# A change to a kernel

A Trainium2 kernel in raw Bass. Each change is traced through the code before it is run; then its result is given, and at the end why.

## The inputs

From the reference program:

~~~python
D_MODEL = 1024
BATCH = 1
SEQ = 512
DEPTH = 2
GRID_W = 64
CTX_LEN = 256
MIX_W = D_MODEL
DA_HEAD_DIM = 64
DA_W = MIX_W // 2
DA_HEADS = DA_W // (2 * DA_HEAD_DIM)
FN_W = MIX_W - DA_W
FN_GROUPS = 4
FN_GW = FN_W // FN_GROUPS
Q_BLOCK = 128
ROPE_THETA = 10000.0
ROPE_AXIS_DIM = DA_HEAD_DIM // 2
HY_FILTER_EMB = 33
HY_FILTER_HIDDEN = 64
HY_DECAY_TARGET = 1e-2
HY_FAST_DECAY = 0.3
HY_SLOW_DECAY = 1.5
FFN_HIDDEN = ((8 * D_MODEL // 3 + 127) // 128) * 128
N_MOD = 6
LN_EPS = 1e-5
F32 = jnp.float32
N_MIXERS = 2
N_HEADS = 8
HEAD_DIM = D_MODEL // N_HEADS
CHUNK = 64
N_GROUPS = 4
EXPERTS_PER_GROUP = 8
N_EXPERTS = N_GROUPS * EXPERTS_PER_GROUP
TOP_K = 2
D_EXPERT = D_MODEL // 2
MOE_BLOCK = 128
EPS = 1e-6
_drawn_inputs = setup_inputs
def setup_inputs(seed=0):
    out = dict(first_inputs(seed))
    for name, value in second_inputs(seed + 1).items():
        if name != "x":
            out[name + "_2"] = value
    return out
def setup_inputs(seed=0):
    import zlib
    import numpy as np
    out = dict(_drawn_inputs(seed))
    spreads = {}
    factors = {'ffn_conv_b': 3.782,
     'da_lam_q2': 2.94,
     'da_subln_g': 8.0,
     'hy_conv_b': 3.182,
     'hy_f_b1': 3.11,
     'hy_f_freq': 4.501,
     'ctx_2': 3.297,
     'c_ctx_2': 4.459,
     'onorm_a_2': 3.862}
    for name, (base, spread) in spreads.items():
        noise = np.random.default_rng([zlib.crc32(name.encode()), seed]).standard_normal(out[name].shape)
        drawn = base * np.exp(spread * noise) if base else spread * noise
        out[name] = jnp.asarray(drawn.astype(out[name].dtype))
    for name, factor in factors.items():
        out[name] = (out[name] * factor).astype(out[name].dtype)
    return out
~~~

## The kernel

This version passes the check below. Parts that the changes do not touch are left out, as marked.

~~~python
import math
from contextlib import ExitStack
import numpy as np
import concourse.bass as bass
from concourse import mybir
F32 = mybir.dt.float32
F32R = mybir.dt.float32r
I32 = mybir.dt.int32
U32 = mybir.dt.uint32
ALU = mybir.AluOpType
ACT = mybir.ActivationFunctionType
AX = mybir.AxisListType
ds = bass.ds
P = 128
D = 1024
KD = D // P
T = 512
TC = 256
# ... lines 19 to 25 left out
NT = T // P
NTC = TC // P
NTA = NT + NTC
KEYS = TC + T
# ... lines 30 to 33 left out
GRID_W = 64
# ... lines 35 to 56 left out
def _const_layout():
    at = 0
    for name, n in (("ident", P), ("ones", P), ("one_over_d", P), ("one_over_p", P), ("swap", P),
# ... lines 60 to 65 left out
def _constants():
# ... lines 67 to 71 left out
    put("ident", j == i)
    put("ones", 1.0)
    put("one_over_d", 1.0 / D)
# ... lines 75 to 108 left out
    out = {"const": c, "masks": masks, "rope": rope, "fm_cs": cs, "fm_l": fl, "hy_fwd": fwd,
           "hy_back": back, "hy_z": z, "hy_decay": decay}
    return {k: np.ascontiguousarray(v, dtype=np.float32) for k, v in out.items()}
class Core:
# ... lines 113 to 115 left out
        parts = (("fixed", 0, RING0), ("ring", RING0, W0), ("work", W0, ARENA))
# ... lines 117 to 119 left out
        self.ps = stack.enter_context(nc.psum_tensor("psum", [P, 8, 512], F32))
# ... lines 121 to 130 left out
    def shared(self, name, n):
        if name not in self.kept:
            self.kept[name] = [self.sem(name), 0]
        s, base = self.kept[name]
        self.kept[name][1] += n
        return s, base
# ... lines 137 to 142 left out
    def view(self, at, *dims):
        n = int(np.prod(dims))
        v = self.columns(at, n)
        if len(dims) == 1:
            return v
        names = "abcde"[:len(dims)]
        return v.rearrange(f"p ({' '.join(names)}) -> p {' '.join(names)}", **dict(zip(names[:-1], dims[:-1])))
# ... lines 150 to 153 left out
    def pair(self, bank, n):
        return self.ps.rearrange("p b n -> p (b n)")[:, 512 * bank:512 * bank + n]
    def const(self, name):
        a, n = _CONST_COLS[name]
        return self.columns(CONST0 + a, n)
# ... lines 159 to 179 left out
    def load_slab(self, sp, n):
        if n >= SLOTS:
            sp.wait_ge(self.slab_out[n % SLOTS], n // SLOTS)
        for (off, dims), src in self.slabs[n][0]:
            sp.dma_start(self.view(RING0 + (n % SLOTS) * SLOT + off, *dims), src)\
# ... lines 185 to 201 left out
class Stage:
    def __init__(self, core):
        self.c = core
    def tensor(self, pe): pass
    def scalar(self, act): pass
    def vector(self, dve): pass
    def gpsimd(self, pool): pass
    def sync(self, sp): pass
class Load(Stage):
# ... lines 211 to 213 left out
    def scalar(self, act):
        c, d = self.c, self.c.d
        act.dma_start(c.view(CONST0, NCONST), d["const"]).then_inc(self.loaded, 16)
# ... lines 217 to 233 left out
class Modulation(Stage):
    def __init__(self, core, layer, w, bias, cond, cond_ctx, acc=None, slabs=(0, 12)):
# ... lines 236 to 238 left out
        self.first, self.slabs = slabs[0], slabs[1] - slabs[0]
# ... lines 240 to 271 left out
    def tensor_slab(self, pe, s):
        c = self.c
        q = self.before(s)
        for i, (_, col) in enumerate(self.jobs[s]):
            pe.wait_ge(self.summed, self.base + q + i + 1)
            for j in range(4):
                ins = pe.matmul(c.ps[:, 7, col + j:col + j + 1], c.view(self.acc + 512 * ((q + i) % 4) + 128 * j, P),
                                c.const("ones")[:, 0:1], start=True, stop=True)
# ... lines 280 to 308 left out
        dve.tensor_tensor(v, v, self.c.pars(gain), ALU.mult)
class Norm(Stage):
    def __init__(self, core, src, dst, tokens, centre, scale, shift, scratch=None, after=None):
        super().__init__(core)
        self.scratch = W0 if scratch is None else scratch
# ... lines 314 to 329 stand in the diff
        self.next, self.first = stage, first
    def wait_tile(self, eng, k):
        if self.after:
            eng.wait_ge(self.tiles, self.after.tiles0 + k + 1)
    def early(self, pe, k):
        if self.centre:
            self.mean_tile(pe, k)
        else:
            self.var_tile(pe, k)
    def mean_tile(self, pe, k):
        self.wait_tile(pe, k)
        ins = pe.matmul(self.c.ps[:, 0, 0:self.t], self.c.const("one_over_d"), self.src[:, k, :],
                        start=(k == 0), stop=(k == KD - 1))
# ... lines 343 to 354 stand in the diff
        c = self.c
        began = self.after is not None and self.after.leads
        if self.centre and not began:
            for k in range(KD):
                self.mean_tile(pe, k)
# ... lines 360 to 387 stand in the diff
        return k if self.first else KD + k
    def square(self, act, k):
        if not self.centre:
            self.wait_tile(act, k)
        src = self.dst if self.centre else self.src
        act.activation(self.c.view(self.scratch + 512 * k, self.t), src[:, k, :], ACT.Square).then_inc(self.act, 1)
    def scalar(self, act):
        c, t = self.c, self.t
        if self.next and self.first:
            self.next.open_units(act)
        for k in range(KD):
            if self.centre:
                act.wait_ge(self.dve, self.dve0 + k + 1)
# ... lines 401 to 408 stand in the diff
            v = self.dst[:, k, :]
            if self.shift is None:
                ins = act.activation(v, v, ACT.Copy, scale=self.scale(k))
            else:
                ins = act.activation(v, v, ACT.Identity, scale=self.scale(k), bias=self.shift(k))
            ins.then_inc(self.tiles, 1)
            if self.next:
                act.wait_ge(self.tiles, self.tiles0 + k + 1)
                self.next.parts.lift(act, self.part(k))
    leads = False
UNITS = 3
# ... lines 420 to 423 left out
def three(c, pe, out, w_high, w_low, x_high, x_low, start, stop):
    for i, (w, x) in enumerate(((w_high, x_high), (w_high, x_low), (w_low, x_high))):
        ins = pe.matmul(out, c.rounded(w), c.rounded(x), start=(start and i == 0), stop=(stop and i == 2))
    return ins
class Parts:
    def __init__(self, core, src, src_high, count, units):
        self.c = core
        self.src = [(v[:, k, :], h[:, k, :]) for v, h in zip(src, src_high) for k in range(KD)]
        self.units = units
        self.raised, self.raised0 = core.shared("parts_raised", len(self.src))
        self.cut, self.cut0 = core.shared("parts_cut", len(self.src) + 1)
        self.made, self.made0 = core.shared("parts_high", count)
        self.low, self.low0 = core.shared("parts_low", count - 1)
    def unit_high(self, u):
        return self.units[u % len(self.units)]
    def open_high(self, act, first, second):
        high(self.c, act, self.unit_high(0), first).then_inc(self.made, 1)
        high(self.c, act, self.unit_high(1), second).then_inc(self.made, 1)
    def lift(self, act, q):
        v, v_high = self.src[q]
        high(self.c, act, v_high, v).then_inc(self.raised, 1)
    def open_low(self, dve, first):
        dve.wait_ge(self.made, self.made0 + 1)
        low(self.c, dve, first, self.unit_high(0)).then_inc(self.cut, 1)
    def lower(self, dve, q):
        v, v_high = self.src[q]
        dve.wait_ge(self.raised, self.raised0 + q + 1)
        low(self.c, dve, v, v_high).then_inc(self.cut, 1)
    def make_high(self, act, u, w, full, done):
        if full:
            act.wait_ge(full, done)
        high(self.c, act, self.unit_high(u), w).then_inc(self.made, 1)
    def make_low(self, pool, u, w):
        pool.wait_ge(self.made, self.made0 + u + 1)
        low(self.c, pool, w, self.unit_high(u)).then_inc(self.low, 1)
    def ready(self, pe, u):
        if u == 0:
            pe.wait_ge(self.cut, self.cut0 + 1)
        else:
# ... lines 463 to 468 stand in the diff
            if u == 0:
                self.ready_source(pe, k)
            x, x_high = self.src[k]
            ins = three(self.c, pe, out, self.unit_high(u)[:, k, :], w[:, k, :], x_high, x, k == 0, k == KD - 1)
        return ins
def unit_ring(core, at, n):
    return [core.view(at + KD * P * u, KD, P) for u in range(n)]
class Project(Stage):
    def __init__(self, core, w, src, gate, keep, room):
# ... lines 478 to 482 left out
        self.full, self.base = core.shared("tile_full", KD)
        self.parts = Parts(core, [src], [core.view(room, KD, T)], KD, unit_ring(core, room + KD * T, UNITS))
    def unit(self, m):
        return self.c.slot(self.n[m // 4], KD, 512)[:, :, P * (m % 4):P * (m % 4) + P]
    def tensor(self, pe):
        c = self.c
        for m in range(KD):
            self.parts.product(pe, c.ps[:, m, :], m, self.unit(m)).then_inc(self.full, 1)
# ... lines 491 to 496 left out
    def scalar(self, act):
        c = self.c
        c.arrived(act, self.n[0])
        self.parts.open_high(act, self.unit(0), self.unit(1))
        for k in range(KD):
            self.parts.lift(act, k)
        self.parts.make_high(act, 2, self.unit(2), None, 0)
        for m in range(UNITS, KD):
            if m == 4:
                c.arrived(act, self.n[1])
            self.parts.make_high(act, m, self.unit(m), self.full, self.base + m - UNITS + 1)
            if not self.norm.centre and m > UNITS:
                self.norm.square(act, m - UNITS - 1)
    def vector(self, dve):
        c = self.c
        self.parts.open_low(dve, self.unit(0))
        for k in range(KD):
            self.parts.lower(dve, k)
        for m in range(1, UNITS):
            self.parts.make_low(dve, m, self.unit(m))
# ... lines 517 to 519 left out
        for m in range(KD):
            if m + UNITS < KD:
                self.parts.make_low(dve, m + UNITS, self.unit(m + UNITS))
            dve.wait_ge(self.full, self.base + m + 1)
            dve.scalar_tensor_tensor(out=c.x[:, m, :], in0=c.ps[:, m, :], scalar=self.gate(m),
                                     in1=c.x[:, m, :], op0=ALU.mult, op1=ALU.add).then_inc(self.tiles, 1)
A_Q = W0
A_K = A_Q + HEADS * T
# ... lines 528 to 536 left out
A_MIX = H0
A_HIGH = A_P + 4 * T
A_UNIT = A_HIGH + KD * T
class AttentionIn(Stage):
    BESIDE = [2, 5, 8, 12, 14, 17, 19, 20]
    def __init__(self, core, side):
# ... lines 543 to 554 left out
        self.full, self.base = core.shared("tile_full", len(self.tiles))
        self.free, self.freed = core.shared("tile_used", len(self.tiles))
        self.h_high, self.hc_high = core.view(A_HIGH, KD, T), core.view(A_V + 512 * NTC, KD, TC)
        self.v_high = core.view(A_UNIT, KD, 512)
        self.parts = Parts(core, [core.h, core.hc], [self.h_high, self.hc_high], 16, unit_ring(core, A_UNIT, 4))
    def unit(self, u):
        w = self.c.slot(self.n["qkfv"[u // 4]], KD, 512)
        if u >= 12:
            return w[:, 2 * (u - 12):2 * (u - 12) + 2, :].rearrange("p k n -> p (k n)")
# ... lines 564 to 569 stand in the diff
    def tensor(self, pe):
        c = self.c
        def swap(r):
            pe.wait_ge(self.rope_in, r + 1)
            pe.matmul(c.ps[:, 4 + r % 2, :], c.const("swap"), c.view(A_RAW + 512 * (r % 2), T),
                      start=True, stop=True).then_inc(self.swapped, 1)
        for i, (kind, m) in enumerate(self.tiles):
# ... lines 577 to 580 left out
            if kind == "v":
                hi, lo, cols = ((self.hc_high, c.hc, slice(P * m, P * m + P)) if m < NTC else
                                (self.h_high, c.h, slice(P * (m - NTC), P * (m - NTC) + P)))
                for k in range(KD):
                    if m == 0 and k % 2 == 0:
                        self.parts.ready(pe, 12 + k // 2)
                    ins = three(c, pe, ps, hi[:, k, cols], lo[:, k, cols], self.v_high[:, k, :], w[:, k, :],
                                k == 0, k == KD - 1)
            else:
                u = {"q": 0, "k": 4, "kc": 4, "f": 8}[kind] + m
                x_high, x, n = (self.hc_high, c.hc, TC) if kind == "kc" else (self.h_high, c.h, T)
                self.parts.ready(pe, u)
                for k in range(KD):
                    if i == 0:
                        self.parts.ready_source(pe, k)
                    if (kind, m) == ("kc", 0):
                        self.parts.ready_source(pe, KD + k)
                    ins = three(c, pe, ps[:, 0:n], self.unit_high(u)[:, k, :], self.unit(u)[:, k, :],
                                x_high[:, k, :], x[:, k, :], k == 0, k == KD - 1)
            ins.then_inc(self.full, 1)
# ... lines 601 to 608 left out
    def gpsimd(self, pool):
        for u in range(1, 16):
            w, w_high = self.unit(u), self.unit_high(u)
            pool.wait_ge(self.parts.made, self.parts.made0 + u + 1)
            low(self.c, pool, w, w_high).then_inc(self.parts.low, 1)
    def scalar(self, act):
# ... lines 615 to 619 left out
        for u in range(2, 16):
            if u in (4, 8, 12):
                c.arrived(act, self.n["qkfv"[u // 4]])
            if u >= 4:
                act.wait_ge(self.full, self.base + (u - 4 if u < 8 else u) + 1)
            high(c, act, self.unit_high(u), self.unit(u)).then_inc(self.parts.made, 1)
    def vector(self, dve):
# ... lines 627 to 629 left out
        def rotate(r):
            m = r % 4
            dst = c.view(A_Q + T * m, T) if r < 4 else c.view(A_K + KEYS * m + TC, T)
# ... lines 633 to 635 left out
            dve.tensor_tensor(dst, c.view(A_RAW + 512 * (r % 2), T), cos, ALU.mult)
            dve.drain()
            dve.tensor_tensor(dst, dst, tmp, ALU.add)
        for i, (kind, m) in enumerate(self.tiles):
            dve.wait_ge(self.full, self.base + i + 1)
# ... lines 641 to 646 left out
            elif kind == "kc":
                dve.tensor_copy(c.view(A_K + KEYS * m, TC), ps[:, 0:TC]).then_inc(self.free, 1)
            elif kind == "v":
# ... lines 650 to 657 left out
class Attention(Stage):
# ... lines 659 to 700 left out
    def tensor(self, pe):
        c = self.c
        pe.wait_ge(self.lam_prod, 1)
        pe.matmul(c.ps[:, 7, 0:2], c.const("ones")[0:64, :], self.lamp[0:64, :], start=True, stop=True)\
# ... lines 705 to 707 left out
        for h in range(HEADS):
            for t in range(NT):
# ... lines 710 to 715 left out
                for kt in range(NTA):
                    ins = pe.transpose(c.ps[:, 4 + kt // 4, P * (kt % 4):P * (kt % 4) + P],
                                       self.e(i, 0)[:, P * kt:P * kt + P], c.const("ident"))
# ... lines 719 to 727 left out
            pe.matmul(c.ps[:, 7, :], c.const("one_over_p"), c.view(A_TMP, T), start=True, stop=True)\
                .then_inc(self.ms, 1)
    def scalar(self, act):
# ... lines 731 to 734 left out
        for h in range(HEADS):
# ... lines 736 to 747 left out
            act.activation(c.view(A_TMP + T, T), c.ps[:, 7, :], ACT.Sqrt, bias=c.eps(0)).then_inc(self.std, 1)
    def vector(self, dve):
# ... lines 750 to 760 left out
        for h in range(HEADS):
            for t in range(NT):
                i = NT * h + t
                dve.wait_ge(self.exp, i + 1)
                dve.reciprocal(self.sm, self.sm)
# ... lines 766 to 778 left out
            dve.reciprocal(rstd, rstd)
            dve.drain()
            dst = c.view(A_MIX + T * h, T)
            dve.tensor_tensor(dst, c.ps[:, 6, :], rstd, ALU.mult)
            dve.drain()
            dve.tensor_scalar(dst, dst, self.gain, None, ALU.mult).then_inc(self.out_used, 1)
class FourierMix(Stage):
    def __init__(self, core):
        super().__init__(core)
        self.table, self.full, self.free, self.done = (core.sem("fm_" + n) for n in ("table", "full", "free", "done"))
# ... lines 789 to 794 left out
    def tensor(self, pe):
        c = self.c
        pe.wait_ge(self.table, 32)
        for i in range(16):
# ... lines 799 to 801 left out
            pe.matmul(c.ps[:, i % 4, 0:256], c.view(A_F + T * g + P * t, P), self.cs, start=True, stop=True)\
                .then_inc(self.full, 1)
# ... lines 804 to 810 left out
    def vector(self, dve):
        c = self.c
        for i in range(16):
            g, t = i // NT, i % NT
            dve.wait_ge(self.full, i + 1)
# ... lines 816 to 819 left out
F_ACT = W0
# ... lines 821 to 829 left out
class FfnIn(Stage):
    def __init__(self, core, i, side):
# ... lines 832 to 845 left out
        self.full, self.full0 = core.shared("tile_full", 2 * NF)
        self.centre, self.centre0 = core.shared("tile_centre", 2 * NF)
        self.conv, self.conv0 = core.shared("tile_used", 2 * NF)
        self.gelu, self.gelu0 = core.shared("gelu", NF)
        self.parts = Parts(core, [core.h], [core.view(F_PARTS, KD, T)], 2 * NF, unit_ring(core, F_PARTS + KD * T, UNITS))
# ... lines 851 to 856 stand in the diff
    def tensor(self, pe):
        c = self.c
        for j, (s, q) in enumerate(self.tiles):
# ... lines 860 to 866 stand in the diff
            if q == 3:
                c.used(pe.drain(), n)
    def scalar(self, act):
        c, i = self.c, self.i
        def make_high(j, done):
            if j < 2 * NF:
                if j % 4 == 0:
                    c.arrived(act, self.n[j // 4])
                self.parts.make_high(act, j, self.unit(j), self.full if done else None, done)
        make_high(2, 0)
        for j, (s, q) in enumerate(self.tiles):
            m = 2 * s + q % 2 + NF * (q // 2)
            act.wait_ge(self.full, self.full0 + j + 1)
            make_high(j + UNITS, self.full0 + j + 1)
# ... lines 881 to 885 left out
            act.activation(buf, c.ps[:, j % 7, :], ACT.Identity, scale=c.par(f"ffn_conv_w{i}1", m),
                           bias=c.par(f"ffn_conv_b{i}", m)).then_inc(self.centre, 1)
            if q >= 2:
                a = 4 * s + q - 2
                act.wait_ge(self.conv, self.conv0 + a + 1)
                act.activation(c.view(F_ACT + T * (2 * s + q - 2), T), c.view(F_BUF + T * (q - 2), T), ACT.Gelu)\
# ... lines 892 to 898 stand in the diff
            m = 2 * s + q % 2 + NF * (q // 2)
            dve.wait_ge(self.centre, self.centre0 + j + 1)
            buf = c.view(F_BUF + T * q, T)
            ins = conv3(dve, buf, c.ps[:, j % 7, :], c.par(f"ffn_conv_w{i}0", m), c.par(f"ffn_conv_w{i}2", m), T)
            if q >= 2:
# ... lines 904 to 906 left out
                dst = c.view(F_ACT + T * g, T)
                ins = dve.tensor_tensor(dst, dst, buf, ALU.mult)
            ins.then_inc(self.conv, 1)
            if j + UNITS < 2 * NF:
                self.parts.make_low(dve, j + UNITS, self.unit(j + UNITS))
# ... lines 912 to 915 left out
class FfnOut(Stage):
    def __init__(self, core, i, gate):
# ... lines 918 to 922 left out
        self.full, self.base = core.shared("tile_full", KD)
# ... lines 924 to 930 left out
    def row_high(self, kt):
        return self.c.view(F_BUF + D * (kt % UNITS), D)
    def src(self, kt):
        return self.c.view(F_ACT + T * kt, T)
    def src_high(self, kt):
        return self.c.view(F_BUF + D * UNITS + T * (kt % UNITS), T)
    def tensor(self, pe):
        c = self.c
        for kt in range(NF):
            pe.wait_ge(self.cut, self.cut0 + kt + 1)
            pe.wait_ge(self.low, self.low0 + kt + 1)
            for m in range(KD):
                cols = slice(P * m, P * m + P)
                ins = three(c, pe, c.ps[:, m, :], self.row_high(kt)[:, cols], self.row(kt)[:, cols],
                            self.src_high(kt), self.src(kt), kt == 0, kt == NF - 1)
                if kt == NF - 1:
                    ins.then_inc(self.full, 1)
# ... lines 948 to 951 left out
    def scalar(self, act):
        c = self.c
        for kt in range(NF):
            if kt % 4 == 0:
                c.arrived(act, self.n[kt // 4])
            if kt >= UNITS:
                act.wait_ge(self.free, self.free0 + kt - UNITS + 1)
            high(c, act, self.row_high(kt), self.row(kt)).then_inc(self.made, 1)
            high(c, act, self.src_high(kt), self.src(kt)).then_inc(self.raised, 1)
    def vector(self, dve):
        c = self.c
        for kt in range(NF):
# ... lines 964 to 966 left out
            low(c, dve, self.src(kt), self.src_high(kt)).then_inc(self.cut, 1)
        dve.tensor_scalar(c.x, c.x, ALPHA, None, ALU.mult)
        dve.drain()
        for m in range(KD):
            dve.wait_ge(self.full, self.base + m + 1)
# ... lines 972 to 984 left out
class HyenaFilter(Stage):
# ... lines 986 to 1005 left out
        core.hy_norm = core.view(ADA0 + 256 - 16, KD)
# ... lines 1007 to 1029 left out
    def vector(self, dve):
# ... lines 1031 to 1048 left out
        for t in range(NT):
            for q in range(4):
                i = 4 * t + q
                dst = (self.hf if q < 2 else self.hb)[:, t, 512 * (q % 2):512 * (q % 2) + 512]
                dve.wait_ge(self.raw, i + 1)
                ins = dve.tensor_tensor(dst, c.ps[:, i % 4, :], self.decay[:, t, 512 * (q % 2):512 * (q % 2) + 512],
                                        ALU.mult)
                if t == 0 and q >= 2:
                    dve.drain()
                    ins = dve.memset(dst[0:1, :], 0.0)
# ... lines 1059 to 1070 left out
        dve.reciprocal(c.hy_norm, c.ps[:, 7, 0:KD])
# ... lines 1072 to 1075 left out
    def tensor(self, pe):
# ... lines 1077 to 1091 left out
        for m in range(KD):
            for t in range(NT):
                ins = pe.matmul(c.ps[:, 7, m:m + 1], self.absum[:, t, P * m:P * m + P], c.const("ones")[:, 0:1],
# ... lines 1095 to 1097 left out
        for j in range(16):
# ... lines 1099 to 1101 left out
            src = self.hf if part == 0 else self.hb
            for t in range(NT):
                ins = pe.matmul(c.ps[:, j % 4, :], self.tab[:, part, t, P * f:P * f + P],
                                src[:, t, 512 * half:512 * half + 512], start=(t == 0), stop=(t == NT - 1))
            ins.then_inc(self.spec, 1)
        pe.wait_ge(self.spec_out, 16)
class HyenaIn(Stage):
    def __init__(self, core, side):
# ... lines 1110 to 1120 left out
        self.full, self.full0 = core.shared("tile_full", 24)
        self.centre, self.centre0 = core.shared("tile_centre", 24)
        self.conv, self.conv0 = core.shared("tile_used", 24)
        self.parts = Parts(core, [core.h], [core.view(Y_TAB, KD, T)], 24, unit_ring(core, HC0, 2))
    def unit(self, j):
        return self.c.slot(self.n[j // 4], KD, 512)[:, :, P * (j % 4):P * (j % 4) + P]
    def dst(self, j):
        c = self.c
        if j < 8:
            return c.view(Y_HB + T * j, T)
# ... lines 1131 to 1136 stand in the diff
    def tensor(self, pe):
        c = self.c
        for j, m in enumerate(self.order):
# ... lines 1140 to 1146 stand in the diff
                self.side.tensor_slab(pe, j // 2 - 2)
        for s in (10, 11):
            self.side.tensor_slab(pe, s)
    def scalar(self, act):
        c = self.c
        for j, m in enumerate(self.order):
            act.wait_ge(self.full, self.full0 + j + 1)
            if j + 2 < 24:
                if (j + 2) % 4 == 0:
                    c.arrived(act, self.n[(j + 2) // 4])
                self.parts.make_high(act, j + 2, self.unit(j + 2), None, 0)
            if 10 <= j < 16:
                act.wait_ge(self.conv, self.conv0 + j - 1)
            act.activation(self.dst(j), c.ps[:, j % 7, :], ACT.Identity, scale=c.par("hy_conv_w1", m),
                           bias=c.par("hy_conv_b", m)).then_inc(self.centre, 1)
    def gpsimd(self, pool):
        for j in range(1, 24):
            self.parts.make_low(pool, j, self.unit(j))
    def vector(self, dve):
        c = self.c
        self.side.vector_slab(dve, 0)
        for j, m in enumerate(self.order):
            dve.wait_ge(self.centre, self.centre0 + j + 1)
            ins = conv3(dve, self.dst(j), c.ps[:, j % 7, :], c.par("hy_conv_w0", m), c.par("hy_conv_w2", m), T)
            if 8 <= j < 16:
                dve.drain()
                x1 = self.dst(j - 8)
                ins = dve.tensor_tensor(x1, x1, self.dst(j), ALU.mult)
# ... lines 1175 to 1178 left out
class HyenaConv(Stage):
# ... lines 1180 to 1187 left out
        core.mix = self.x0
# ... lines 1189 to 1192 left out
    def tensor(self, pe):
        c = self.c
        for i in range(8):
# ... lines 1196 to 1198 left out
            for m in range(4):
                ins = pe.transpose(c.ps[:, i % 4, P * m:P * m + P], self.v[:, 4 * half + m, P * t:P * t + P],
                                   c.const("ident"))
# ... lines 1202 to 1256 left out
class ShortConv(Stage):
    def __init__(self, core):
        super().__init__(core)
        w = core.d["w_in_b_2"][0]
        self.order = [m for part in (1, 2, 0) for m in range(8 * part, 8 * part + 8)]
        self.n = [core.slab(k_slab(w, P * self.order[4 * s], P * self.order[4 * s] + 512)) for s in range(6)]
        self.full, self.full0 = core.shared("tile_full", 24)
        self.free, self.free0 = core.shared("tile_used", 24)
# ... lines 1265 to 1270 stand in the diff
    def tensor(self, pe):
        c = self.c
# ... lines 1273 to 1279 stand in the diff
        c = self.c
        self.parts.make_high(act, 2, self.unit(2), None, 0)
        for j in range(UNITS, 24):
            if j % 4 == 0:
                c.arrived(act, self.n[j // 4])
            self.parts.make_high(act, j, self.unit(j), self.full, self.full0 + j - UNITS + 1)
# ... lines 1286 to 1292 stand in the diff
            ps = c.ps[:, j % 8, :]
            u, y = c.view(B_U + T * m, T), c.view(B_Y + T * m, T)
            if j + UNITS < 24:
                self.parts.make_low(dve, j + UNITS, self.unit(j + UNITS))
            dve.wait_ge(self.full, self.full0 + j + 1)
# ... lines 1298 to 1307 left out
            for tap, name in ((-1, "conv_b0"), (1, "conv_b2")):
                dve.drain()
                if m < 4:
                    uv = u.rearrange("p (r g) -> p r g", r=rows)
                    yv = y.rearrange("p (r g) -> p r g", r=rows)
                    src = uv[:, :, 0:GRID_W - 1] if tap < 0 else uv[:, :, 1:GRID_W]
                    dst = yv[:, :, 1:GRID_W] if tap < 0 else yv[:, :, 0:GRID_W - 1]
                else:
                    src = u[:, 0:T - GRID_W] if tap < 0 else u[:, GRID_W:T]
                    dst = y[:, GRID_W:T] if tap < 0 else y[:, 0:T - GRID_W]
                dve.scalar_tensor_tensor(out=dst, in0=src, scalar=c.par(name, m), in1=dst,
# ... lines 1319 to 1342 left out
class DeltaGates(Stage):
    def __init__(self, core):
        super().__init__(core)
        self.n = core.slab(k_slab(core.d["w_in_a_2"][0], 4 * D, 4 * D + 32))
        (self.rows, self.full, self.sigmoid, self.shifted, self.soft, self.gate, self.summed) = (
            core.sem("gate_" + n) for n in ("rows", "full", "sigmoid", "shifted", "soft", "gate", "summed"))
# ... lines 1349 to 1352 left out
    def tensor(self, pe):
# ... lines 1354 to 1356 left out
        for t in range(NTA):
            for k in range(KD):
                src = c.hc[:, k, P * t:P * t + P] if t < NTC else c.h[:, k, P * (t - NTC):P * (t - NTC) + P]
                ins = pe.matmul(c.ps[:, 0, 32 * t:32 * t + 32], src, w[:, k, :], start=(k == 0), stop=(k == KD - 1))
        ins.then_inc(self.full, 1)
        c.used(pe.drain(), self.n)
        pe.wait_ge(self.gate, 1)
        pe.matmul(c.ps[:, 1, 0:96], c.const("cum_f"), c.view(G_G, 96), start=True, stop=True)
        pe.matmul(c.ps[:, 2, 0:96], c.const("cum_b"), c.view(G_G, 96), start=True, stop=True).then_inc(self.summed, 1)
    def scalar(self, act):
# ... lines 1367 to 1372 left out
        act.wait_ge(self.full, 1)
# ... lines 1374 to 1381 left out
    def vector(self, dve):
        c = self.c
        def row(v):
            return v.unsqueeze(1).to_broadcast([P, NTA, 16])
# ... lines 1386 to 1399 left out
class DeltaHeads(Stage):
    PER = {"slab": 64, "full": 6, "centre": 5, "conv": 5, "silu": 5, "square": 3, "sumsq": 4,
           "std": 2, "root": 2, "unit": 2, "turned": 2, "turned_out": 2, "cols": 2, "rows": 2, "grown": 2, "tt": 2, "eg": 1,
# ... lines 1403 to 1405 left out
    def __init__(self, core):
# ... lines 1407 to 1419 left out
        self.root = v(G_MIX + KD * T + T, 14)
        core.mix = v(G_MIX, KD, T)
        self.before = len(core.slabs)
        slots = [RING0 + SLOT * ((self.before + i) % SLOTS) for i in range(SLOTS)]
        self.slab_high = v(slots[1], 4, KD, P)
        self.src = {False: (v(slots[2], KD, T), core.h, T), True: (v(slots[3], KD, TC), core.hc, TC)}
# ... lines 1426 to 1443 left out
    def pool_head(self, pool, h):
# ... lines 1445 to 1450 left out
        def grown(l):
            last = P - 1 if l == 0 else 0
# ... lines 1453 to 1455 left out
            pool.tensor_copy(self.gl[:, l, :], g.rearrange("p (t n) -> p t n", n=P)[:, :, last])
        def mask(l):
            m = self.c.view(G_MASK + P * (7 * l + 1), P).unsqueeze(1).to_broadcast([P, NTA, P])
# ... lines 1459 to 1474 left out
        for l in range(2):
            beta = self.beta[:, l, :].unsqueeze(2).to_broadcast([P, NTA, P])
# ... lines 1477 to 1486 left out
    def wait_mixed(self, eng, h, name, n):
        first = {"cols": 1, "square": 2, "sumsq": 2, "std": 1, "root": 1}[name]
# ... lines 1489 to 1495 left out
    def sync(self, sp):
# ... lines 1497 to 1506 left out
        with sp.Fori(0, DHEADS - 1) as h:
            self.wait(sp, h, "full", 6)
            load(h + 1)
        self.wait(sp, DHEADS - 1, "full", 6)
# ... lines 1511 to 1519 left out
    def vector(self, dve):
        for q, (x_high, x, _) in enumerate(self.src.values()):
            for k in range(KD):
                dve.wait_ge(self.raised, self.raised0 + KD * q + k + 1)
                low(self.c, dve, x[:, k, :], x_high[:, k, :]).then_inc(self.cut, 1)
# ... lines 1525 to 1528 left out
        self.unit(dve, 0, 0)
# ... lines 1530 to 1532 left out
    def scalar(self, act):
        for part in range(4):
            self.weight_high(act, 0, part)
        for x_high, x, _ in self.src.values():
            for k in range(KD):
                high(self.c, act, x_high[:, k, :], x[:, k, :]).then_inc(self.raised, 1)
# ... lines 1539 to 1546 left out
    def project(self, pe, h, i, ks):
        c = self.c
        part, ctx = self.TILES[i]
        x_high, x, n = self.src[ctx]
        first = isinstance(h, int)
# ... lines 1552 to 1555 left out
        for k in ks:
            if first and i < 2:
                pe.wait_ge(self.cut, self.cut0 + (KD if ctx else 0) + k + 1)
            ins = three(c, pe, c.ps[:, 4 + i % 4, 0:n], self.slab_high[:, part, k, :], self.slab_dst()[:, part, k, :],
                        x_high[:, k, :], x[:, k, :], k == 0, k == KD - 1)
        if ks[-1] == KD - 1:
            ins.then_inc(self.s["full"], 1)
    def lengths(self, pe, h, squares, roots):
        c, ident = self.c, self.c.const("ident")
# ... lines 1565 to 1571 left out
        pe.wait_ge(self.s["root"], roots + 1)
# ... lines 1573 to 1583 left out
    def turn_keys(self, pe, h):
        self.wait(pe, h, "unit", 2)
# ... lines 1586 to 1594 left out
    def evacuate(self, act, h, i):
# ... lines 1596 to 1599 left out
        self.wait(act, h, "full", i + 1)
        if i < 5:
            act.activation(self.dest(i), c.ps[:, 4 + i % 4, 0:TC if ctx else T], ACT.Copy, scale=self.col(1, part))\
                .then_inc(s["centre"], 1)
# ... lines 1604 to 1608 left out
    def convolve(self, dve, h, i):
        part, ctx = self.TILES[i]
        self.wait(dve, h, "centre", i + 1)
# ... lines 1612 to 1622 left out
    def roots(self, act, sums, bank, cols):
        act.wait_ge(self.s["sumsq"], sums + 1)
        n = cols.stop - cols.start
        act.activation(self.root[:, cols], self.c.ps[:, bank, 0:n], ACT.Sqrt, bias=self.c.eps(1)).then_inc(self.s["std"], 1)
    def invert(self, dve, std, cols):
        dve.wait_ge(self.s["std"], std + 1)
        dve.reciprocal(self.root[:, cols], self.root[:, cols])
        dve.drain().then_inc(self.s["root"], 1)
    def unit(self, dve, sums, std):
        c = self.c
        self.invert(dve, std, slice(0, NTA + NT))
        dve.wait_ge(self.s["sumsq"], sums + 2)
        for v, rows, scale in ((self.k, c.pair(6, KEYS), 1.0), (self.q, c.ps[:, 4, :], P ** -0.5)):
            dve.scalar_tensor_tensor(out=v, in0=v, scalar=scale, in1=rows, op0=ALU.mult, op1=ALU.mult)\
                .then_inc(self.s["unit"], 1)
    def tensor_head(self, pe, h, more):
        c, s = self.c, self.s
        ident = c.const("ident")
# ... lines 1641 to 1652 left out
        self.wait(pe, h, "unit", 2)
# ... lines 1654 to 1682 left out
        def update(v, l):
            TT, A = self.lane(l, L_TT, NTA, P), self.lane(l, L_A, NTA, P)
            self.wait(pe, h, "a_out", 2 * l + 1 if v == 1 else 4 * v - 3 + l)
            for t in range(NTA):
# ... lines 1687 to 1689 left out
                ins = pe.matmul(c.pair(4 * l + 2, KEYS)[:, cols], A[:, t, :], TT[:, t, :], start=False, stop=True,
                                skip_group_check=True)
# ... lines 1692 to 1747 left out
        self.wait_mixed(pe, h, "root", 2 if more else 1)
        for t in range(NT):
            ins = pe.matmul(c.ps[:, 2, P * t:P * t + P], self.root[:, NTA + NT + t:NTA + NT + t + 1].to_broadcast([P, P]),
                            ident, start=True, stop=True)
# ... lines 1752 to 1816 left out
    def vector_head(self, dve, h, more):
        c, s = self.c, self.s
        for dst, src in ((self.g, G_G), (self.beta, G_BETA), (self.gcum, G_GC)):
# ... lines 1820 to 1830 left out
        ident = c.const("ident").unsqueeze(1).to_broadcast([P, NTA, P])
# ... lines 1832 to 1834 left out
        def decayed(l):
            last = P - 1 if l == 0 else 0
# ... lines 1837 to 1964 left out
        self.both = new(NT, EXPERTS)
# ... lines 1966 to 2130 left out
class Experts(Stage):
# ... lines 2132 to 2160 left out
        first = eng.value_load(self.plan_first[0:1, BLOCKS:BLOCKS + 1], min_val=3, max_val=BLOCKS // 2 - 1)
# ... lines 2162 to 2164 left out
    def unit_high(self, o, u):
        at = (6 * (o + self.i) + u) % self.DEEP
        return self.c.view(M_HI + SLOT // 2 * at, SLOT // 2)
# ... lines 2168 to 2174 left out
    def sync(self, sp):
        sp.wait_ge(self.c.stage_end, 4 * self.number)
        first, more = self.steps(sp)
        def load(step, i, o, j, fresh=False, after=None):
# ... lines 2179 to 2184 left out
            src = (self.w1, self.w3, self.w2)[j][ds(e, 1)].rearrange("a (k p) n -> p (a k) n", p=P)
            sp.dma_start(self.slot(s, *((KD, 512) if j < 2 else (4, D))), src).then_inc(self.w_in[s], 16)
# ... lines 2187 to 2236 left out
        first, more = self.steps(pool)
# ... lines 2238 to 2262 left out
    def tensor(self, pe):
        c = self.c
        ident = c.const("ident")
        first, more = self.steps(pe)
# ... lines 2267 to 2331 left out
    def scalar(self, act):
        c = self.c
        first, more = self.steps(act)
        def make_high(i, o, u):
# ... lines 2336 to 2340 left out
            act.activation(c.rounded(self.unit_high(o, u)), self.unit_raw(o, u), ACT.Copy).then_inc(self.made, 1)
# ... lines 2342 to 2393 left out
    def vector(self, dve):
        c = self.c
        first, more = self.steps(dve)
        def make_low(i, o, u):
            dve.wait_ge(self.made, self.units(i, o, u))
            low(c, dve, self.unit_raw(o, u), self.unit_high(o, u)).then_inc(self.low, 1)
        def product(i, o):
            dve.wait_ge(self.silu, 2 * i + (o + 2))
            self.wait_units(dve, i, o, 3)
            dve.wait_ge(self.hturned, 2 * i + (o + 1))
            dve.tensor_tensor(self.hh, self.s_sb, c.ps[:, 3, :], ALU.mult).then_inc(self.prod, 1)
# ... lines 2405 to 2512 left out
        before = add(Norm(c, c.x, c.h, T, True, g(i, 1), g(i, 0), scratch=Y_HF if i else W0), joined=True)
# ... lines 2514 to 2568 left out
        core = Core(nc, d, stack)
# ... lines 2570 to 2661 left out
~~~

## The check

Each version is built for the chip and then run in the instruction-level simulator with its race detector on. The run must end, and the outputs must be finite and agree with the reference within bounds. A version can fail by a data race, a semaphore race, a deadlock, NaN or inf, wrong values, a read of memory that it has not written, or a refusal by the build. The simulator fills memory that was never written with NaN and refuses most reads of bytes that still belong to an earlier tile.

## Change 1, to the kernel above

~~~diff
--- before.py
+++ after.py
@@ -314,16 +314,16 @@
         self.src, self.dst, self.t, self.centre = src, dst, tokens, centre
         self.scale, self.shift = scale, shift
         self.after, self.next = after, None
-        self.pe, self.pe0 = core.shared("norm_pe", 3 if centre else 2)
+        self.pe, self.pe0 = core.shared("norm_pe", 2 if centre else 1)
         self.dve, self.dve0 = core.shared("norm_dve", (KD if centre else 0) + 1 + KD)
         self.act, self.act0 = core.shared("norm_act", KD + 1)
         if centre:
             self.mean_done, self.dve_inv = self.pe0 + 1, self.dve0 + KD + 1
         else:
             self.mean_done, self.dve_inv = None, self.dve0 + 1
-        self.rows_done = self.pe0 + (3 if centre else 2)
+        self.var_done = self.pe0 + (2 if centre else 1)
         self.tiles, self.tiles0 = core.shared("x_tile", KD)
-        self.root = core.view(self.scratch + 512 * KD, NT)
+        self.root = core.view(self.scratch + 512 * KD, tokens)
         self.bank = 1 if centre else 0
         self.behind = 1 if centre else UNITS + 1
     def follow(self, stage, first):
@@ -343,12 +343,9 @@
         if k == KD - 1:
             ins.then_inc(self.pe, 1)
     def var_tile(self, pe, k):
-        n = self.t // P
         pe.wait_ge(self.act, self.act0 + k + 1)
-        for b in range(n):
-            ins = pe.matmul(self.c.ps[:, self.bank, b:b + 1], self.c.view(self.scratch + 512 * k + P * b, P),
-                            self.c.const("one_over_d")[:, 0:1], start=(k + b == 0), stop=(k == KD - 1),
-                            skip_group_check=True)
+        ins = pe.matmul(self.c.ps[:, self.bank, 0:self.t], self.c.const("one_over_d"),
+                        self.c.view(self.scratch + 512 * k, self.t), start=(k == 0), stop=(k == KD - 1))
         if k == KD - 1:
             ins.then_inc(self.pe, 1)
     def tensor(self, pe):
@@ -360,28 +357,23 @@
         if self.centre or not began:
             for k in range(KD):
                 self.var_tile(pe, k)
-        pe.wait_ge(self.dve, self.dve_inv)
-        for b in range(self.t // P):
-            ins = pe.matmul(c.ps[:, 2, P * b:P * b + P], self.root[:, b:b + 1].to_broadcast([P, P]), c.const("ident"),
-                            start=True, stop=True)
-        ins.then_inc(self.pe, 1)
     def vector(self, dve):
         c, t = self.c, self.t
-        if self.next and self.first:
-            self.next.parts.open_low(dve, self.next.unit(0))
         if self.centre:
             dve.wait_ge(self.pe, self.mean_done)
             for k in range(KD):
                 dve.tensor_tensor(self.dst[:, k, :], self.src[:, k, :], c.ps[:, 0, 0:t], ALU.subtract)\
                     .then_inc(self.dve, 1)
+        if self.next and self.first:
+            self.next.parts.open_low(dve, self.next.unit(0))
+            self.next.second_low(dve)
         dve.wait_ge(self.act, self.act0 + KD + 1)
-        dve.reciprocal(self.root[:, 0:t // P], self.root[:, 0:t // P])
+        dve.reciprocal(self.root, self.root)
         dve.drain().then_inc(self.dve, 1)
         src = self.dst if self.centre else self.src
-        dve.wait_ge(self.pe, self.rows_done)
         for k in range(KD + 2):
             if k < KD:
-                dve.tensor_tensor(self.dst[:, k, :], src[:, k, :], c.ps[:, 2, 0:t], ALU.mult).then_inc(self.dve, 1)
+                dve.tensor_tensor(self.dst[:, k, :], src[:, k, :], self.root, ALU.mult).then_inc(self.dve, 1)
             if self.next and k >= 2:
                 self.next.parts.lower(dve, self.part(k - 2))
     def part(self, k):
@@ -401,8 +393,8 @@
                 self.square(act, k)
             elif self.after is None or not self.after.leads or k >= KD - UNITS - 1:
                 self.square(act, k)
-        act.wait_ge(self.pe, self.rows_done - 1)
-        act.activation(self.root[:, 0:t // P], c.ps[:, self.bank, 0:t // P], ACT.Sqrt,
+        act.wait_ge(self.pe, self.var_done)
+        act.activation(self.root, c.ps[:, self.bank, 0:t], ACT.Sqrt,
                        bias=c.eps(0 if self.centre else 1)).then_inc(self.act, 1)
         for k in range(KD):
             act.wait_ge(self.dve, self.dve_inv + k + 1)
@@ -463,6 +455,16 @@
             pe.wait_ge(self.low, self.low0 + u)
     def ready_source(self, pe, q):
         pe.wait_ge(self.cut, self.cut0 + q + 2)
+    def first_two(self, pe, outs, ws):
+        self.ready(pe, 0)
+        self.ready(pe, 1)
+        last = []
+        for k in range(KD):
+            self.ready_source(pe, k)
+            x, x_high = self.src[k]
+            last = [three(self.c, pe, outs[u], self.unit_high(u)[:, k, :], ws[u][:, k, :], x_high, x,
+                          k == 0, k == KD - 1) for u in range(2)]
+        return last
     def product(self, pe, out, u, w):
         self.ready(pe, u)
         for k in range(KD):
@@ -564,6 +566,8 @@
         return w[:, :, P * (u % 4):P * (u % 4) + P]
     def unit_high(self, u):
         return self.parts.unit_high(u).rearrange("p k n -> p (k n)") if u >= 12 else self.parts.unit_high(u)
+    def second_low(self, dve):
+        pass
     def open_units(self, act):
         self.c.arrived(act, self.n["q"])
         self.parts.open_high(act, self.unit(0), self.unit(1))
@@ -851,6 +855,8 @@
     def unit(self, j):
         s, q = self.tiles[j]
         return self.c.slot(self.n[s], 2, KD, 256)[:, q // 2, :, P * (q % 2):P * (q % 2) + P]
+    def second_low(self, dve):
+        self.parts.make_low(dve, 1, self.unit(1))
     def open_units(self, act):
         self.c.arrived(act, self.n[0])
         self.parts.open_high(act, self.unit(0), self.unit(1))
@@ -860,7 +866,12 @@
             n = self.n[s]
             if j >= 7:
                 pe.wait_ge(self.conv, self.conv0 + j - 6)
-            self.parts.product(pe, c.ps[:, j % 7, :], j, self.unit(j)).then_inc(self.full, 1)
+            if j == 0:
+                zero, one = self.parts.first_two(pe, (c.ps[:, 0, :], c.ps[:, 1, :]), (self.unit(0), self.unit(1)))
+                zero.then_inc(self.full, 1)
+                one.then_inc(self.full, 1)
+            elif j > 1:
+                self.parts.product(pe, c.ps[:, j % 7, :], j, self.unit(j)).then_inc(self.full, 1)
             if q == 2 and s:
                 for q_side in ([0] if s == 1 else []) + self.beside[s - 1]:
                     self.side.tensor_slab(pe, q_side)
@@ -892,7 +903,7 @@
                     .then_inc(self.gelu, 1)
     def vector(self, dve):
         c, i = self.c, self.i
-        for j in range(1, UNITS):
+        for j in range(2, UNITS):
             self.parts.make_low(dve, j, self.unit(j))
         self.side.vector_slab(dve, 0)
         for j, (s, q) in enumerate(self.tiles):
@@ -1131,6 +1142,8 @@
         if j < 16:
             return c.view(Y_BUF + T * (j % 2), T)
         return c.view(Y_HF + T * (j - 16), T)
+    def second_low(self, dve):
+        pass
     def open_units(self, act):
         self.c.arrived(act, self.n[0])
         self.parts.open_high(act, self.unit(0), self.unit(1))
@@ -1140,7 +1153,12 @@
             n = self.n[j // 4]
             if j >= 7:
                 pe.wait_ge(self.conv, self.conv0 + j - 6)
-            self.parts.product(pe, c.ps[:, j % 7, :], j, self.unit(j)).then_inc(self.full, 1)
+            if j == 0:
+                zero, one = self.parts.first_two(pe, (c.ps[:, 0, :], c.ps[:, 1, :]), (self.unit(0), self.unit(1)))
+                zero.then_inc(self.full, 1)
+                one.then_inc(self.full, 1)
+            elif j > 1:
+                self.parts.product(pe, c.ps[:, j % 7, :], j, self.unit(j)).then_inc(self.full, 1)
             if j % 4 == 3:
                 c.used(pe.drain(), n)
             if j % 2 == 0 and j >= 4:
@@ -1265,6 +1283,8 @@
         self.parts = Parts(core, [core.h], [core.view(B_END, KD, T)], 24, unit_ring(core, B_END + KD * T, UNITS))
     def unit(self, j):
         return self.c.slot(self.n[j // 4], KD, 512)[:, :, P * (j % 4):P * (j % 4) + P]
+    def second_low(self, dve):
+        self.parts.make_low(dve, 1, self.unit(1))
     def open_units(self, act):
         self.c.arrived(act, self.n[0])
         self.parts.open_high(act, self.unit(0), self.unit(1))
@@ -1273,7 +1293,12 @@
         for j, m in enumerate(self.order):
             if j >= 8:
                 pe.wait_ge(self.free, self.free0 + j - 7)
-            self.parts.product(pe, c.ps[:, j % 8, :], j, self.unit(j)).then_inc(self.full, 1)
+            if j == 0:
+                zero, one = self.parts.first_two(pe, (c.ps[:, 0, :], c.ps[:, 1, :]), (self.unit(0), self.unit(1)))
+                zero.then_inc(self.full, 1)
+                one.then_inc(self.full, 1)
+            elif j > 1:
+                self.parts.product(pe, c.ps[:, j % 8, :], j, self.unit(j)).then_inc(self.full, 1)
             if j % 4 == 3:
                 c.used(pe.drain(), self.n[j // 4])
     def scalar(self, act):
@@ -1286,7 +1311,7 @@
     def vector(self, dve):
         c = self.c
         rows = T // GRID_W
-        for j in range(1, UNITS):
+        for j in range(2, UNITS):
             self.parts.make_low(dve, j, self.unit(j))
         for j in range(24):
             m = j % 8
~~~

### Trace

1. The hunks, in order.
- Norm.__init__: `norm_pe` reserves 2 or 1 instead of 3 or 2. `rows_done` becomes `var_done`. `root` grows from 4 columns to `tokens` columns at scratch+4096.
- var_tile: per-block columns become one [128, t] matmul on bank `self.bank`.
- Norm.tensor: the wait on `dve_inv` and the bank 2 broadcast go.
- Norm.vector: `open_low` moves behind the subtraction, `second_low` is added, the reciprocal covers t columns, and the multiply reads `root` from SBUF.
- Norm.scalar: Sqrt covers t columns.
- Parts.first_two is new, interleaving units 0 and 1.
- `second_low` is added in AttentionIn and HyenaIn (pass) and in FfnIn and ShortConv (make_low 1).
- Tensor loops of FfnIn, HyenaIn and ShortConv: j=0 does both products and j=1 does none.
- FfnIn.vector and ShortConv.vector start at j=2.

2. Arithmetic of the variance. `lhsT` is `one_over_d`, 128x128 filled with 1/1024; `rhs` is the square of tile k, [128, t]. The result puts the mean of squares of each token on all 128 partitions. The output is 512 fp32 = 2 KiB, one bank. start holds at k=0 and stop at k=7. Sqrt over [P, t], reciprocal, then dst[:, k, :] times root [P, t] gives the same scaling as before. With t=256 root has 256 columns, and so does `dst`. Shapes and values agree.

3. Counts of `norm_pe`. Centred: the mean increments at k=7 (pe0+1) and the variance at k=7 (pe0+2); `var_done` = pe0+2. Uncentred: one increment, `var_done` = pe0+1. The reservations 2 and 1 match. `norm_dve` keeps KD + 1 + KD and `norm_act` keeps KD+1, with the same increments.

4. Same-engine read after write on root. Do the multiplies see a stale reciprocal? The lines are `dve.reciprocal(self.root, self.root)`, `dve.drain().then_inc(self.dve, 1)`, then the multiply. The drain stands between them. ACT's Sqrt write is covered by the DVE wait on act0+KD+1.

5. PE lost its wait on `dve_inv`. Can it now overwrite a bank still being read? Take the context norm behind the first norm, both centred. Its mean writes bank 0, which DVE read in eight subtractions. The first norm's last var_tile waited for square 7, and `square` k comes after `act.wait_ge(self.dve, self.dve0 + k + 1)`, so all eight reads are over. Its variance then writes bank 1 only after its own square 0. ACT reaches that square after finishing the first norm's Sqrt read. Uncentred, bank 0 is protected by the same square wait. The missing PE wait therefore opens nothing here.

6. Root reuse between those two norms. The second Sqrt writes root on ACT. ACT passed `act.wait_ge(self.dve, self.dve_inv + k + 1)` for k=7 in the first norm, so all reads of the old root have completed.

7. Early variance inside Project. Does the wider [128, 512] write to bank 0 hit a result still being read? var_tile(0) waits for square 0, which follows wait_tile(0). That tile's increment is on the DVE operation reading ps bank 0. The centred mean_tile(0) waits for the same tile. Later variance tiles stay in the same bank. Closed.

8. first_two against norm banks. Banks 0 and 1 are written from k=0 after `ready_source(pe, 0)`, cut0+2. That increment is `lower(0)`, after lift(0), after the first x_tile activation, after Sqrt and after the first DVE multiply. The bank 0 subtractions and the Sqrt read of bank 0 or 1 are all earlier. Both groups use `start`, but in different 2 KiB banks, and the Trainium skill's PSUM page limits the clearing of bits to the written bank.

9. Increments from first_two. At k=7 `last` holds unit 0's third matmul and unit 1's third matmul. `zero.then_inc` gives full0+1 and `one.then_inc` gives full0+2. The TensorE page says that MATMULs complete in program order. At j=0 ACT waits full0+1 and reads bank 0, while PE may finish bank 1: different banks. FfnIn's make_high(3) overwrites ring unit 0, whose last reader is `zero`. HyenaIn's make_high(2) overwrites ring entry 0 of 2, the same case. At j=1 HyenaIn's make_high(3) overwrites entry 1 after full0+2. At j=2 and above the ordinary product runs; for j=23 nothing differs.

10. Does first_two wait for a low part produced too late? FfnIn: Norm.vector runs open_low (made0+1), then make_low(1) (made0+2); ACT's open_units produces both at the start of Norm.scalar. ready(1) waits low0+1, then met before DVE enters the multiply loop. ShortConv is identical. HyenaIn: Pool's loop starts at j=1 and needs only made0+2. DVE then supplies `cut` through lower(7) without needing PE. No cycle appears. The remaining lows begin at j=2, with no duplicate or missing increment: 2, 3, and so on up to the last.

11. Moved open_low. DVE waits first for the mean, which PE makes from previous tiles or ready x, needing neither cut nor made. ACT waits on DVE's subtractions, now earlier. Semaphore `parts_low` gets its DVE increment in Norm rather than in FfnIn. When Project precedes, DVE has passed `full` for all eight products, so PE's waits on older low values are behind it.

12. Where do the 508 additional root columns fall? For scratch W0 they are W0+4096 to W0+4607. ShortConv's high parts are at B_END and FfnIn's at F_PARTS, with F_ACT = W0 ahead. F_ACT takes 22·512 columns, as FFN_HIDDEN is 2816, though F_PARTS's own definition is left out. AttentionIn has A_Q at W0, A_K from W0+2048 for 4·768 columns up to W0+5120, with parts at A_HIGH and at A_V; A_V's definition is left out. FfnIn writes F_ACT only after its products, hence after the multiplies.

13. For layer 1 scratch is Y_HF, and root is Y_HF+4096 to Y_HF+4607. HyenaIn's high copy is at Y_TAB and is lifted while root is read, so an overlap there would be a race. The Y_ addresses are left out. The printed lines show Y_HF carrying eight tiles of 512, and they do not place Y_TAB directly behind it.

14. Weighing. Banks, counts and drains all close. The riskiest new access is the DVE read of the wide root during lifts and the early write of bank 1 in first_two. The latter closes by `ready_source`; the former rests on the unseen layout, with no printed line against it. The forecast is a pass, with the remaining doubt on a race at the wider root.

Verdict before the run: it passes the check (chance of passing: 80 in 100).

### Result

The version failed with a data race.

~~~text
PsumBankConflict: PSUM bank conflict (core 0): PE WRITE(psum) and the earlier Activation READ(psum) both use PSUM bank 1, partitions 0-31, and nothing orders them: the earlier instruction is Activation instruction #41 and engine PE is only synchronized with Activation instructions through #40.
Prior Instruction I-11264 : ACT Activation wait:S[norm_pe]>=4 out=[dt.float32@work_set+4096:[[24338, 128], [1, 256]]] in=[dt.float32@psum_set+512:[[4096, 128], [1, 256]], dt.float32@fixed_set+1024:[[12478, 128], [1, 1]], 1, 0] func=ActivationFunctionType.Sqrt  update:S[norm_act]++1
Current Instruction I-1203 :  PE Matmult wait:S[parts_low]>=1 out=[dt.float32@psum_set+512:[[4096, 128], [1, 512]]] in=[dt.float32r@work_rounded_set+15360:[[24338, 128], [1, 512]], dt.float32r@work_rounded_set+20480:[[24338, 128], [1, 128]]] start_tensor_calc=True stop_tensor_calc=False tile_size=(128, 128) tile_position=(0, 0) 
~~~

## Trying a fix

The message sets PE's matmul into bank 1, with `start_tensor_calc=True` and a wait of `parts_low` >= 1, against Activation's Sqrt reading 256 columns of bank 1 after `norm_pe` >= 4. Two centred norms reserve two increments each, so this is the context norm. The weights lie 5120 past 15360: `KD * T` plus `KD * P`, ring unit 1 of `AttentionIn`. Its first tile waits only for the sources of `h`; the second starts on `low` while the context Sqrt may still read. Step 5 looked only at the next norm's writes. The removed `pe.wait_ge(self.dve, self.dve_inv)` had ordered this, since DVE inverted after Sqrt. PE must again know that Sqrt has ended. Waiting at the end of `Norm.tensor` covers every following stage and needs no broadcast.

~~~diff
--- before.py
+++ after.py
@@ -358,4 +358,5 @@
             for k in range(KD):
                 self.var_tile(pe, k)
+        pe.wait_ge(self.act, self.act0 + KD + 1)
     def vector(self, dve):
         c, t = self.c, self.t
~~~

`act0 + KD + 1` is the Sqrt's own increment, already awaited by DVE, so no count changes. Sqrt needs variance matmuls that PE issues before the new wait, and the removed wait on `dve_inv` implied the same event, so a new cycle is unlikely. Subtractions from bank 0 precede the squares. The remaining risk is a second fault, above all the wider `root` at `Y_HF` against regions whose addresses are left out. A pass is likelier. Chance of passing: 82 in 100.

The patched version passed the check.

The run confirms that PE's wait for the Sqrt ends the race and adds no deadlock; the patched version was not run on a chip. This cures the fault, giving up PE's early start on `AttentionIn` beside the context Sqrt. "waits only for the sources of `h`" omits `ready(pe, 0)`. Reading unit 1 as the second tile guesses at the left-out `self.tiles`. The spacing of 5120 also fits the rings of `Project`, `FfnIn` and `ShortConv`; naming `AttentionIn` rests further on `parts_low` >= 1, a count from zero, and on the left-out order of the stages. `ready_source(pe, KD)` before that tile could also serve.

## Why change 1 failed

The PSUM page gives the rule: a TensorE write and a ScalarE read of one bank and quadrant at once raise `PSUM_COLLISION` and can return wrong data, so on a chip the results could be wrong whenever the two overlap (not run there). Something must therefore order them. Before the change that was an indirect chain, from ACT's Sqrt through DVE's reciprocal and drain to PE.

The trace in hindsight. Step 5 asked the right question about the removed `dve_inv` wait, but followed PE only from the first norm into the context norm. It ended "opens nothing here" without following PE out of the last norm.

Step 8 then examined only `first_two`, where `ready_source(pe, 0)` does follow the Sqrt of the one norm that lifts that source. AttentionIn has two sources: `Parts(core, [core.h, core.hc], ...)`. Waits for index k prove progress on `h`; `ready_source(pe, KD + k)`, which would prove it for `hc`, comes only at `("kc", 0)`.

Step 14's "Banks, counts and drains all close" was thus false. The doubt that it kept, the wide root against the unseen layout, was not the fault: the patched version passed with that root unchanged. The bank 0 argument of step 5 does hold: square 7 follows all eight subtractions.

Two slips do not bear on the result. Step 9 calls `zero` the last reader of ring unit 0, but `zero` is the third matmul of `three` and reads `w_low`; the last reader is the matmul just before it, so waiting for `zero` still suffices. Step 12 gives the 508 added columns the range of the whole root; they begin at W0+4100.

To carry over. When a change removes a wait, list the other engines' last accesses that it ordered, PSUM reads by bank included, and follow the waiting engine into every stage that can come next until something else orders them, including stages whose code for that engine the diff leaves alone. Where a stage has two sources from two norms, check which norm each of its waits really proves finished.
